# Half-width norm statistics finished on VectorE and GpSimd, with one weight-slab residual moved to GpSimd

A Trainium2 kernel in raw Bass, reviewed for correctness before it was run.

## The reference

~~~python
import math
import jax, jax.numpy as jnp
from jax import lax
import numpy as np
D_MODEL = 1024
BATCH = 1
SEQ = 512
DEPTH = 2
ATT_HEADS = 8
ATT_KV_HEADS = 2
HEAD_DIM = 64
WINDOW = 128
ROT_DIM = HEAD_DIM // 4
ROPE_THETA = 500000.0
SGU_GROUPS = 8
SGU_GROUP_DIM = 64
CHUNK = 128
CONV_WIDTH = 3
CONV_DIM = D_MODEL
D_FF = 2816
PLE_DIM = 256
N_EVEN = (DEPTH + 1) // 2
N_ODD = DEPTH // 2
ALPHA = (2 * DEPTH) ** 0.25
BETA = (8 * DEPTH) ** -0.25
LN_EPS = 1e-5
Q_W = ATT_HEADS * HEAD_DIM
KV_W = ATT_KV_HEADS * HEAD_DIM
SGU_W = SGU_GROUPS * SGU_GROUP_DIM
AB_IN = Q_W + 2 * KV_W + 2 * SGU_W
AB_OUT = Q_W + SGU_W
kernel_name = "hybrid_gmlp_swa_shortconv_deepnorm"
def layer_norm(x, g, b):
    xf = x.astype(jnp.float32)
    mu = jnp.mean(xf, axis=-1, keepdims=True)
    var = jnp.mean(jnp.square(xf - mu), axis=-1, keepdims=True)
    y = (xf - mu) * lax.rsqrt(var + LN_EPS)
    return (y * g.astype(jnp.float32) + b.astype(jnp.float32)).astype(x.dtype)
def swiglu(x, w_gate, w_up, w_down):
    return (jax.nn.silu(x @ w_gate) * (x @ w_up)) @ w_down
def partial_rotary(x, positions):
    half = ROT_DIM // 2
    inv = jnp.power(ROPE_THETA, -jnp.arange(half, dtype=jnp.float32) * (2.0 / ROT_DIM))
    ang = positions.astype(jnp.float32)[..., None] * inv
    cos = jnp.cos(ang)[:, :, None, :]
    sin = jnp.sin(ang)[:, :, None, :]
    xf = x.astype(jnp.float32)
    x1 = xf[..., :half]
    x2 = xf[..., half:ROT_DIM]
    rot = jnp.concatenate([x1 * cos - x2 * sin, x2 * cos + x1 * sin, xf[..., ROT_DIM:]], axis=-1)
    return rot.astype(x.dtype)
def sliding_window_sink_attention(q, k, v, sinks):
    b, s = q.shape[0], q.shape[1]
    nb = s // WINDOW
    g = ATT_HEADS // ATT_KV_HEADS
    qb = q.reshape(b, nb, WINDOW, ATT_KV_HEADS, g, HEAD_DIM)
    def band(t):
        tb = t.reshape(b, nb, WINDOW, ATT_KV_HEADS, HEAD_DIM)
        prev = jnp.pad(tb, ((0, 0), (1, 0), (0, 0), (0, 0), (0, 0)))[:, :-1]
        return jnp.concatenate([prev, tb], axis=2)
    kb, vb = band(k), band(v)
    scores = jnp.einsum('bnqhgd,bnkhd->bnhgqk', qb, kb).astype(jnp.float32) * (HEAD_DIM ** -0.5)
    qi = jnp.arange(WINDOW)[:, None]
    kj = jnp.arange(2 * WINDOW)[None, :]
    diff = qi + WINDOW - kj
    blk = jnp.arange(nb)[:, None, None]
    valid = (diff >= 0) & (diff < WINDOW) & (blk * WINDOW + kj - WINDOW >= 0)
    scores = jnp.where(valid[None, :, None, None], scores, -1e30)
    sink = jnp.broadcast_to(sinks.astype(jnp.float32).reshape(1, 1, ATT_KV_HEADS, g, 1, 1),
                            scores.shape[:-1] + (1,))
    probs = jax.nn.softmax(jnp.concatenate([scores, sink], axis=-1), axis=-1)[..., :-1]
    out = jnp.einsum('bnhgqk,bnkhd->bnqhgd', probs.astype(vb.dtype), vb)
    return out.reshape(b, s, ATT_HEADS * HEAD_DIM)
def chunked_sgu(u, v, ln_g, ln_b, w_s, b_s):
    b, s = u.shape[0], u.shape[1]
    nc = s // CHUNK
    u = jax.nn.gelu(u)
    v = layer_norm(jax.nn.gelu(v), ln_g, ln_b)
    vc = v.reshape(b, nc, CHUNK, SGU_GROUPS, SGU_GROUP_DIM)
    w = w_s * jnp.tril(jnp.ones((CHUNK, CHUNK), dtype=w_s.dtype))
    mixed = jnp.einsum('gts,bcsgd->bctgd', w, vc) + jnp.transpose(b_s)[None, None, :, :, None]
    return u * mixed.reshape(b, s, SGU_W)
def short_conv_mixer(x, w_in, conv_w, w_out):
    s = x.shape[1]
    gate_b, gate_c, z = jnp.split(x @ w_in, 3, axis=-1)
    zp = jnp.pad(gate_c * z, ((0, 0), (CONV_WIDTH - 1, 0), (0, 0)))
    y = conv_w[0] * zp[:, 0:s]
    for t in range(1, CONV_WIDTH):
        y = y + conv_w[t] * zp[:, t:t + s]
    return (gate_b * y) @ w_out
def setup_inputs(seed: int = 0) -> dict:
    key = jax.random.key(seed)
    ks = jax.random.split(key, 24)
    nrm = jax.random.normal
    f32 = jnp.float32
    x = nrm(ks[0], (BATCH, SEQ, D_MODEL), f32)
    p = nrm(ks[1], (DEPTH, BATCH, SEQ, PLE_DIM), f32)
    offset = jax.random.randint(ks[2], (BATCH, 1), 0, 4096, dtype=jnp.int32)
    positions = offset + jnp.arange(SEQ, dtype=jnp.int32)[None, :]
    ln_g = 1.0 + 0.02 * nrm(ks[3], (DEPTH, 3, D_MODEL), f32)
    ln_b = 0.02 * nrm(ks[4], (DEPTH, 3, D_MODEL), f32)
    ffn_w_gate = nrm(ks[5], (DEPTH, 2, D_MODEL, D_FF), f32) * D_MODEL ** -0.5
    ffn_w_up = nrm(ks[6], (DEPTH, 2, D_MODEL, D_FF), f32) * D_MODEL ** -0.5
    ffn_w_down = nrm(ks[7], (DEPTH, 2, D_FF, D_MODEL), f32) * (D_FF ** -0.5 * BETA)
    ab_w_in = nrm(ks[8], (N_EVEN, D_MODEL, AB_IN), f32) * D_MODEL ** -0.5
    ab_sinks = nrm(ks[9], (N_EVEN, ATT_HEADS), f32)
    sgu_ln_g = 1.0 + 0.02 * nrm(ks[10], (N_EVEN, SGU_W), f32)
    sgu_ln_b = 0.02 * nrm(ks[11], (N_EVEN, SGU_W), f32)
    sgu_w_s = nrm(ks[12], (N_EVEN, SGU_GROUPS, CHUNK, CHUNK), f32) * CHUNK ** -0.5
    sgu_b_s = 1.0 + 0.1 * nrm(ks[13], (N_EVEN, SGU_GROUPS, CHUNK), f32)
    ab_w_out = nrm(ks[14], (N_EVEN, AB_OUT, D_MODEL), f32) * (AB_OUT ** -0.5 * BETA)
    sc_w_in = nrm(ks[15], (N_ODD, D_MODEL, 3 * CONV_DIM), f32) * D_MODEL ** -0.5
    sc_conv_w = nrm(ks[16], (N_ODD, CONV_WIDTH, CONV_DIM), f32) * CONV_WIDTH ** -0.5
    sc_w_out = nrm(ks[17], (N_ODD, CONV_DIM, D_MODEL), f32) * (CONV_DIM ** -0.5 * BETA)
    ple_w_proj = nrm(ks[18], (DEPTH, PLE_DIM, D_MODEL), f32) * PLE_DIM ** -0.5
    ple_w_gate = nrm(ks[19], (DEPTH, D_MODEL, D_MODEL), f32) * D_MODEL ** -0.5
    return {"x": x, "p": p, "positions": positions, "ln_g": ln_g, "ln_b": ln_b,
            "ffn_w_gate": ffn_w_gate, "ffn_w_up": ffn_w_up, "ffn_w_down": ffn_w_down,
            "ab_w_in": ab_w_in, "ab_sinks": ab_sinks, "sgu_ln_g": sgu_ln_g, "sgu_ln_b": sgu_ln_b,
            "sgu_w_s": sgu_w_s, "sgu_b_s": sgu_b_s, "ab_w_out": ab_w_out,
            "sc_w_in": sc_w_in, "sc_conv_w": sc_conv_w, "sc_w_out": sc_w_out,
            "ple_w_proj": ple_w_proj, "ple_w_gate": ple_w_gate}
def reference(x, p, positions, ln_g, ln_b, ffn_w_gate, ffn_w_up, ffn_w_down,
              ab_w_in, ab_sinks, sgu_ln_g, sgu_ln_b, sgu_w_s, sgu_b_s, ab_w_out,
              sc_w_in, sc_conv_w, sc_w_out, ple_w_proj, ple_w_gate):
    b, s = x.shape[0], x.shape[1]
    g = ATT_HEADS // ATT_KV_HEADS
    splits = [Q_W, Q_W + KV_W, Q_W + 2 * KV_W, Q_W + 2 * KV_W + SGU_W]
    for i in range(DEPTH):
        ff1 = swiglu(x, ffn_w_gate[i, 0], ffn_w_up[i, 0], ffn_w_down[i, 0])
        x = layer_norm(ALPHA * x + 0.5 * ff1, ln_g[i, 0], ln_b[i, 0])
        j = i // 2
        if i % 2 == 0:
            h = x @ ab_w_in[j]
            q, k, v, su, sv = jnp.split(h, splits, axis=-1)
            q = partial_rotary(q.reshape(b, s, ATT_HEADS, HEAD_DIM), positions)
            q = q.reshape(b, s, ATT_KV_HEADS, g, HEAD_DIM)
            k = partial_rotary(k.reshape(b, s, ATT_KV_HEADS, HEAD_DIM), positions)
            v = v.reshape(b, s, ATT_KV_HEADS, HEAD_DIM)
            att = sliding_window_sink_attention(q, k, v, ab_sinks[j])
            sgu = chunked_sgu(su, sv, sgu_ln_g[j], sgu_ln_b[j], sgu_w_s[j], sgu_b_s[j])
            mix = jnp.concatenate([att, sgu], axis=-1) @ ab_w_out[j]
        else:
            mix = short_conv_mixer(x, sc_w_in[j], sc_conv_w[j], sc_w_out[j])
        x = layer_norm(ALPHA * x + mix, ln_g[i, 1], ln_b[i, 1])
        ff2 = swiglu(x, ffn_w_gate[i, 1], ffn_w_up[i, 1], ffn_w_down[i, 1])
        x = layer_norm(ALPHA * x + 0.5 * ff2, ln_g[i, 2], ln_b[i, 2])
        x = x + (p[i] @ ple_w_proj[i]) * jax.nn.sigmoid(x @ ple_w_gate[i])
    return x
_drawn_inputs = setup_inputs
def setup_inputs(seed=0):
    import zlib
    import numpy as np
    out = dict(_drawn_inputs(seed))
    spreads = {}
    factors = {'ab_sinks': 8.0, 'sgu_ln_g': 8.0, 'sgu_ln_b': 8.0, 'sgu_b_s': 3.789}
    for name, (base, spread) in spreads.items():
        noise = np.random.default_rng([zlib.crc32(name.encode()), seed]).standard_normal(out[name].shape)
        drawn = base * np.exp(spread * noise) if base else spread * noise
        out[name] = __import__('jax').numpy.asarray(drawn.astype(out[name].dtype))
    for name, factor in factors.items():
        out[name] = (out[name] * factor).astype(out[name].dtype)
    return out
~~~

## The kernel before

This version passed the check below.

Parts that the change does not touch are left out, as marked.

~~~python
from contextlib import ExitStack
import concourse.bass as bass
import numpy as np
from concourse import mybir
F32 = mybir.dt.float32
F32R = mybir.dt.float32r
I32 = mybir.dt.int32
ALU = mybir.AluOpType
ACT = mybir.ActivationFunctionType
AX = mybir.AxisListType
P = 128
T = 512
TH = T // 2
D = 1024
DT = D // P
DEPTH = 2
D_FF = 2816
FT = D_FF // P
FT_GROUPS = (8, 8, 6)
PLE_T = 256 // P
RING = 4
SLAB = 8 * P
HEADS, KV_HEADS, HEAD_DIM = 8, 2, 64
QT = HEADS * HEAD_DIM // P
BLOCKS = T // P
UNITS = BLOCKS * QT
STEPS = UNITS // 2 + 2
ROT_HALF = 8
ROPE_THETA = 500000.0
ALPHA = (2 * DEPTH) ** 0.25
LN_EPS = 1e-5
MASKED = 1e30
MAGIC = 1.5 * 2.0 ** 23
TWO_PI = 2 * np.pi
HEAD = 3
X_CHUNKS = ((0, 1), (1, 2), (2, 4), (4, 8))
PIECES = ((0, 2), (2, 4), (4, 8))
# ... lines 38 to 63 left out
def build_program(nc, xT, pT, positions, ln_gb, w_up, w_down8, w_down6, w_mix0, w_mix1, w_ple,
                  sinks, sgu_gb, sgu_wT, sgu_b, conv_w, consts, outT):
    FIRST, AUX_ONLY, N_SLABS = plan_slabs()
    def uses(n):
        return sum(1 for m in range(n % RING, n, RING) if m not in AUX_ONLY)
    ctx = ExitStack()
    with ctx:
        def sb(name, shape, dt=F32):
            return ctx.enter_context(nc.sbuf_tensor(name, shape, dt))
        def sem(name):
            return ctx.enter_context(nc.semaphore(name))
# ... lines 75 to 125 left out
        bank = [ctx.enter_context(nc.psum_tensor(f"bank{b}", [P, T], F32)) for b in range(8)]
# ... lines 127 to 132 left out
        hi_ready, lo_ready, slab_done = sem("hi_ready"), sem("lo_ready"), sem("slab_done")
        bank_read = [sem(f"bank_read{b}") for b in range(RING)]
        h_hi_ready, h_lo_ready = sem("h_hi_ready"), sem("h_lo_ready")
        x_hi_ready, x_lo_ready = sem("x_hi_ready"), sem("x_lo_ready")
        p_hi_ready, p_lo_ready = sem("p_hi_ready"), sem("p_lo_ready")
        const_ready = sem("const_ready")
        pool_chain, dve_chain, act_chain = sem("pool_chain"), sem("dve_chain"), sem("act_chain")
        square_ready, sums_ready = sem("square_ready"), sem("sums_ready")
        mean_ready, meansq_ready = sem("mean_ready"), sem("meansq_ready")
        mean2_ready = sem("mean2_ready")
        first_product, second_read, second_square = (
            sem("first_product"), sem("second_read"), sem("second_square"))
        first_normed, first_xf, first_hi, first_lo = (
            sem("first_normed"), sem("first_xf"), sem("first_hi"), sem("first_lo"))
        var_ready, std_ready, diag_ready = sem("var_ready"), sem("std_ready"), sem("diag_ready")
        spread_ready, normed_ready, xf_ready = sem("spread_ready"), sem("normed_ready"), sem("xf_ready")
        ple_done, ple_read, mixed_in = sem("ple_done"), sem("ple_read"), sem("mixed_in")
        angle_ready, table_ready = sem("angle_ready"), sem("table_ready")
        rot_done, rot_ready, in_phase_ready = sem("rot_done"), sem("rot_ready"), sem("in_phase_ready")
        v_turned, vz_ready = sem("v_turned"), sem("vz_ready")
        scores_done, scores_read, max_ready, exp_ready = (
            sem("scores_done"), sem("scores_read"), sem("max_ready"), sem("exp_ready"))
        probs_ready, turned, probsT_ready, pv_done = (
            sem("probs_ready"), sem("turned"), sem("probsT_ready"), sem("pv_done"))
        gelu_v, v_var, v_std, v_scaled, v_normed = (
# ... lines 158 to 173 left out
        X_OF = {"load": 0, (0, 0): 1, (0, 1): 2, (0, 2): 3, "ple": 4, (1, 0): 5, (1, 1): 6, (1, 2): 7}
        NORM_OF = {X_OF[layer, which]: 3 * layer + which for layer in range(DEPTH) for which in range(3)}
        WHOLE, FIRST_HALF, SECOND_HALF = None, 0, 1
        CHAIN = [5 * (norm // 3) + 2 * (norm % 3) for norm in range(3 * DEPTH)]
        def halved(layer, which):
            return 2 * layer + which
        def part_of(part, width=T):
            return slice(0, width) if part is WHOLE else slice(part * width // 2, (part + 1) * width // 2)
        def tile_part(buf, k, part):
            c = part_of(part)
            return buf[:, k * T + c.start:k * T + c.stop]
        def statistics_bank(which, part):
            if part is SECOND_HALF:
                return bank[5][:, 8 * which:8 * which + BLOCKS // 2]
            return bank[6 + which][:, part_of(part, BLOCKS)]
        def spread_bank(which, part):
            return bank[(4 if part is SECOND_HALF else 6) + which][:, part_of(part)]
        block = ctx.enter_context(nc.Block())
        @block.sync
        def _(sp):
            def load(n, src, i=0):
                s = n % RING
                if n >= RING:
                    sp.wait_ge(hi_ready, n - RING + 1 + RING * i)
                    sp.wait_ge(lo_ready, n - RING + 1 + RING * i)
                sp.dma_start(raw[:, s, 0:src.shape[-1]], src).then_inc(loaded[s], 16)
            def load_x(c):
                d0, d1 = X_CHUNKS[c]
                sp.dma_start(xf[:, d0 * T:d1 * T], xT[:, d0:d1, :].rearrange("p d t -> p (d t)")).then_inc(x_loaded[c], 16)
            def load_run(n, slabs, src_of):
                start = 0
                if n == 0:
                    load_x(0)
                    for c, (k0, k1) in enumerate(PIECES):
                        for j in range(HEAD):
                            signal = head_loaded[c][j] if c < 2 else loaded[j]
                            sp.dma_start(raw[:, j, k0 * P:k1 * P], src_of(j)[:, k0 * P:k1 * P]).then_inc(signal, 16)
                        load_x(c + 1)
                    load(HEAD, src_of(HEAD))
# ... lines 213 to 238 left out
            for d in range(DT):
                sp.wait_ge(mixed_in, DT + d + 1)
                sp.dma_start(outT[:, d, :], tile(xf, d)).then_inc(out_stored, 16)
            sp.wait_ge(out_stored, 16 * DT)
        @block.gpsimd
        def _(pool):
            nc.gpsimd.memset(mean_col[:, :], 1.0 / D).then_inc(const_ready, 1)
            nc.gpsimd.memset(ones[:, :], 1.0).then_inc(const_ready, 1)
            nc.gpsimd.memset(warm_rhs[:, :], 1.0).then_inc(const_ready, 1)
            nc.gpsimd.memset(eps[:, 0:1], LN_EPS).then_inc(const_ready, 1)
            nc.gpsimd.memset(eps[:, 1:2], 4 * LN_EPS).then_inc(const_ready, 1)
            def split_x(refresh, d, hi, lo, part=WHOLE):
                pool.wait_ge(x_hi_ready, DT * refresh + d + 1)
                if refresh == 0:
                    for c, (d0, _) in enumerate(X_CHUNKS):
                        if d == d0:
                            pool.wait_ge(x_loaded[c], 16)
                elif refresh != X_OF["ple"]:
                    pool.wait_ge(xf_ready, DT * NORM_OF[refresh] + d + 1)
                nc.gpsimd.tensor_tensor(tile_part(lo, d, part), tile_part(xf, d, part),
                                        tile_part(hi, d, part).bitcast(F32), ALU.subtract).then_inc(x_lo_ready, 1)
            for d in range(DT):
                split_x(0, d, a_hi, a_lo)
            nc.gpsimd.memset(kz, 0.0).then_inc(const_ready, 1)
            nc.gpsimd.memset(vz, 0.0).then_inc(const_ready, 1)
            nc.gpsimd.memset(mask, 0.0).then_inc(pool_chain, 1)
            pool.wait_ge(pool_chain, 1)
            nc.gpsimd.affine_select(out=mask[:, 0:P], in_=mask[:, 0:P], compare_op=ALU.is_gt, fill=MASKED,
                                    base=0, pattern=[[1, P]], channel_multiplier=-1).then_inc(const_ready, 1)
            nc.gpsimd.affine_select(out=mask[:, P:2 * P], in_=mask[:, P:2 * P], compare_op=ALU.is_ge,
                                    fill=MASKED, base=0, pattern=[[-1, P]],
                                    channel_multiplier=1).then_inc(const_ready, 1)
            pool.wait_ge(const_loaded, 16 * 8)
            spatial3 = spatial.rearrange("p (g t) -> p g t", g=8)
            nc.gpsimd.affine_select(out=spatial3, in_=spatial3, compare_op=ALU.is_ge, fill=0.0, base=0,
                                    pattern=[[0, 8], [1, P]], channel_multiplier=-1).then_inc(const_ready, 1)
            def norm_part(layer, which, hi, lo):
                if which < 2:
                    for d in range(DT):
                        done = DT * halved(layer, which) + d + 1
                        pool.wait_ge(first_hi, done)
                        pool.wait_ge(first_xf, done)
                        nc.gpsimd.tensor_tensor(tile_part(lo, d, FIRST_HALF), tile_part(xf, d, FIRST_HALF),
                                                tile_part(hi, d, FIRST_HALF).bitcast(F32),
                                                ALU.subtract).then_inc(first_lo, 1)
                for d in range(DT):
                    split_x(X_OF[layer, which], d, hi, lo, WHOLE if which == 2 else SECOND_HALF)
            def mixer_part():
                m0 = FIRST["mix", 0]
                pool.wait_ge(table_ready, 2)
                for r in (3, QT):
                    pool.wait_ge(bank_read[(m0 + r) % RING], uses(m0 + r) + 1)
                    nc.gpsimd.tensor_tensor(inner[:, r - 3, :], tile(q, r) if r < QT else square[:, 0, :], cos,
                                            ALU.mult).then_inc(in_phase_ready, 1)
                for tb in range(BLOCKS):
                    v = tile(v_act, tb)
                    pool.wait_ge(v_scaled, tb + 1)
                    nc.gpsimd.tensor_tensor(v, v, sgu_gain, ALU.mult).then_inc(pool_chain, 1)
                    pool.wait_ge(pool_chain, 2 + tb)
                    nc.gpsimd.tensor_tensor(v, v, sgu_bias, ALU.add).then_inc(v_normed, 1)
            for layer in range(DEPTH):
                x_hi, x_lo, o_hi, o_lo = (a_hi, a_lo, b_hi, b_lo) if layer == 0 else (b_hi, b_lo, a_hi, a_lo)
# ... lines 301 to 309 left out
        def _(act):
            def split_chunk(c):
                act.wait_ge(x_loaded[c], 16)
                for d in range(*X_CHUNKS[c]):
                    nc.scalar.activation(tile(a_hi, d), tile(xf, d), ACT.Copy).then_inc(x_hi_ready, 1)
            act.wait_ge(const_ready, 2)
            nc.scalar.activation(warm_tile[:, 0:1], mean_col[:, 0:1], ACT.Copy)
            split_chunk(0)
            for c, (k0, k1) in enumerate(PIECES):
                for j in range(HEAD):
                    act.wait_ge(head_loaded[c][j] if c < 2 else loaded[j], 16)
                    nc.scalar.activation(w_hi[:, j, k0 * P:k1 * P], raw[:, j, k0 * P:k1 * P],
                                         ACT.Copy).then_inc(head_hi if c < 2 else hi_ready, 1)
                split_chunk(c + 1)
            act.wait_ge(loaded[HEAD], 16)
            nc.scalar.activation(w_hi[:, HEAD, :], raw[:, HEAD, :], ACT.Copy).then_inc(hi_ready, 1)
            act.dma_start(ident_rot[:, :], consts).then_inc(const_loaded, 16)
            act.dma_start(gb[:, :], ln_gb).then_inc(const_loaded, 16)
# ... lines 328 to 335 left out
            def refill(n, i=0):
                m = n + RING
                if m < N_SLABS:
                    act.wait_ge(loaded[m % RING], 16 * (m // RING + 1) + 16 * i)
                    nc.scalar.activation(w_hi[:, m % RING, :], raw[:, m % RING, :], ACT.Copy).then_inc(hi_ready, 1)
            act.wait_ge(const_ready, 5)
            warm(ACT.Silu)
            def up_pair(n, jj, h_tile, i=0):
# ... lines 344 to 348 left out
                refill(n + 1, i)
                act.wait_ge(bank_read[(n + 1) % RING], uses(n + 1) + 1 + i)
                nc.scalar.activation(h_tile, inner[:, jj, :], ACT.Copy).then_inc(h_hi_ready, 1)
            def ffn(layer, half, o_hi):
# ... lines 353 to 579 left out
        def _(dve):
# ... lines 581 to 585 left out
            def refill(n, i=0):
                m = n + RING
                if m < N_SLABS:
                    dve.wait_ge(hi_ready, m + 1 + RING * i)
                    nc.vector.tensor_tensor(w_lo[:, m % RING, :], raw[:, m % RING, :],
                                            w_hi[:, m % RING, :].bitcast(F32), ALU.subtract).then_inc(lo_ready, 1)
            for c, (k0, k1) in enumerate(PIECES):
                for j in range(HEAD):
                    if c < 2:
                        dve.wait_ge(head_hi, HEAD * c + j + 1)
                    else:
                        dve.wait_ge(hi_ready, j + 1)
                    part = slice(k0 * P, k1 * P)
                    nc.vector.tensor_tensor(w_lo[:, j, part], raw[:, j, part], w_hi[:, j, part].bitcast(F32),
                                            ALU.subtract).then_inc(head_lo if c < 2 else lo_ready, 1)
            refill(HEAD - RING)
            def up_pair(n, jj, split, o_hi, o_lo, k, i=0):
                refill(n, i)
                dve.wait_ge(bank_read[n % RING], uses(n) + 1 + i)
                dve.wait_ge(slab_done, n + 2 + RING * i)
                b = (n + 1) % RING
# ... lines 607 to 610 left out
                nc.vector.tensor_tensor(tile(o_lo, k), inner[:, jj, :], tile(o_hi, k).bitcast(F32),
                                        ALU.subtract).then_inc(h_lo_ready, 1)
            def add_into(z, product, first, scale):
                if first:
# ... lines 615 to 621 left out
            def angles():
# ... lines 623 to 638 left out
                link(nc.vector.scalar_tensor_tensor(out=turns, in0=ang, scalar=-1.0, in1=ang,
                                                    op0=ALU.mult, op1=ALU.max))
                nc.vector.tensor_scalar(turns, turns, -1.0, float(np.pi / 2), ALU.mult, ALU.add).then_inc(angle_ready, 1)
            def ffn(layer, half, o_hi, o_lo):
                for g, ft in enumerate(FT_GROUPS):
# ... lines 644 to 654 left out
                        angles()
                    if half == 1 and g == 0:
                        dve.wait_ge(p_hi_ready, layer + 1)
                        nc.vector.tensor_tensor(p_lo[:, :], p_raw, p_hi[:, :].bitcast(F32),
                                                ALU.subtract).then_inc(p_lo_ready, 1)
            def final_products(norm, n0, first, scale, part):
                for d in range(DT):
                    z = tile(xf, d)
                    if d == DT - 1 and part is FIRST_HALF:
                        dve.wait_ge(first_product, halved(norm // 3, norm % 3) + 1)
                        b = (n0 + d) % RING
                        add_into(z[:, 0:TH], bank[b][:, 0:TH], first, scale).then_inc(bank_read[b], 1)
                        refill(n0 + DT - 2)
                        continue
                    add_product(n0 + d, z, first, scale)
                    if 1 <= d < DT - 1:
                        dve.wait_ge(bank_read[(n0 + d) % RING], uses(n0 + d) + 1)
                        nc.vector.tensor_tensor(sum_z[:, :], tile(xf, 0) if d == 1 else sum_z[:, :], z,
                                                ALU.add).then_inc(sums_ready, 1)
                        dve.wait_ge(square_ready, DT * norm + d + 1)
                        nc.vector.tensor_tensor(sum_q[:, :], square[:, 0, :] if d == 1 else sum_q[:, :],
                                                square[:, d % 2, :], ALU.add).then_inc(sums_ready, 1)
                    if d < (DT - 2 if part is FIRST_HALF else DT - 1):
                        refill(n0 + d)
            def columns_of(first_column, part):
                c = part_of(part, BLOCKS)
                return small[:, first_column + c.start:first_column + c.stop]
            def diagonal(which, col, part):
                dst = square[:, which, part_of(part)]
                blocks = BLOCKS if part is WHOLE else BLOCKS // 2
# ... lines 685 to 689 left out
            def variance(norm, part):
                c = CHAIN[norm] + (part or 0)
                mean, mean2, var = (columns_of(first, part) for first in (16, 0, 4))
                dve.wait_ge(mean_ready, c + 1)
                if part is SECOND_HALF:
                    dve.wait_ge(meansq_ready, c + 1)
                link(nc.vector.tensor_copy(mean, statistics_bank(0, part)))
                nc.vector.tensor_tensor(mean2, mean, mean, ALU.mult).then_inc(mean2_ready, 1)
                diagonal(0, mean, part)
                dve.wait_ge(mean2_ready, c + 1)
                dve.wait_ge(meansq_ready, c + 1)
                nc.vector.tensor_tensor(var, statistics_bank(1, part), mean2, ALU.subtract).then_inc(var_ready, 1)
            def inverse_deviation(norm, part):
                c = CHAIN[norm] + (part or 0)
# ... lines 704 to 707 left out
            def norm_tile(norm, d, part, xf_signal, xf_count, signal):
# ... lines 709 to 717 left out
                nc.vector.tensor_tensor(t, t, spread_bank(1, part), ALU.mult).then_inc(signal, 1)
            def normalise(layer, which, n7):
                norm = 3 * layer + which
                variance(norm, WHOLE)
# ... lines 722 to 728 left out
            def normalise_halves(layer, which, n7, first, scale):
                norm, hn = 3 * layer + which, halved(layer, which)
                variance(norm, FIRST_HALF)
                inverse_deviation(norm, FIRST_HALF)
                dve.wait_ge(slab_done, n7 + 1)
                add_into(tile(xf, DT - 1)[:, TH:T], bank[4][:, TH:T], first, scale).then_inc(second_read, 1)
                for d in range(DT):
                    norm_tile(norm, d, FIRST_HALF, first_xf, hn * DT, first_normed)
                    if d == 1:
                        variance(norm, SECOND_HALF)
                    if d == 4:
                        inverse_deviation(norm, SECOND_HALF)
                for d in range(DT):
                    norm_tile(norm, d, SECOND_HALF, xf_ready, norm * DT, normed_ready)
                    if d == 2:
                        refill(n7)
            def attention_mixer(o_hi, o_lo):
                m0, h0 = FIRST["mix", 0], H_BEFORE["mix", 0]
                def rotate(r, src):
                    b = bank[4 + r % 2]
                    if r < 3:
                        dve.wait_ge(bank_read[(m0 + r) % RING], uses(m0 + r) + 1)
                        in_phase = temp[:, 0, :]
                        link(nc.vector.tensor_tensor(in_phase, src, cos, ALU.mult))
                    else:
                        dve.wait_ge(in_phase_ready, r - 2)
                        in_phase = inner[:, r - 3, :]
                    dve.wait_ge(rot_done, r + 1)
                    link(nc.vector.tensor_tensor(temp[:, 1, :], b[:, :], sin, ALU.mult))
                    if r < QT:
                        nc.vector.tensor_tensor(src, in_phase, temp[:, 1, :], ALU.add).then_inc(rot_ready, 1)
                        dve.wait_ge(rot_ready, r + 1)
                    else:
                        for g in range(2):
                            rows = slice(g * HEAD_DIM, (g + 1) * HEAD_DIM)
                            nc.vector.tensor_tensor(kz[rows, g * T:(g + 1) * T], in_phase[rows, :],
                                                    temp[rows, 1, :], ALU.add).then_inc(rot_ready, 1)
                def mask_and_max(u):
                    par, j = u % 2, u % QT
# ... lines 768 to 771 left out
                    nc.vector.scalar_tensor_tensor(
                        out=view, in0=src, scalar=-HEAD_DIM ** -0.5,
                        in1=mask[:, lo:2 * P].unsqueeze(1).broadcast_to([P, 2, 2 * P - lo]),
                        op0=ALU.mult, op1=ALU.add).then_inc(scores_read, 1)
                    dve.wait_ge(scores_read, u + 1)
                    link(nc.vector.tensor_reduce(sm[:, par, 0:2], view, AX.X, ALU.min))
                    ns = nsink[:, 2 * j:2 * j + 2]
                    link(nc.vector.tensor_tensor(sm[:, par, 2:4], sm[:, par, 0:2], ns, ALU.min))
                    nc.vector.tensor_tensor(sm[:, par, 4:6], sm[:, par, 2:4], ns, ALU.subtract).then_inc(max_ready, 1)
                def normalise_probs(u):
                    par = u % 2
# ... lines 783 to 793 left out
                def att_out(n):
# ... lines 795 to 798 left out
                    nc.vector.tensor_tensor(lo, bank[7][:, :].rearrange("p (j t) -> p j t", j=QT),
                                            hi.bitcast(F32), ALU.subtract).then_inc(h_lo_ready, 1)
                link(nc.vector.tensor_scalar(nsink[:, :], nsink[:, :], -1.0, None, ALU.mult))
                dve.wait_ge(const_ready, 10)
                dve.wait_ge(table_ready, 2)
                for j in range(3):
# ... lines 805 to 812 left out
                def spatial(j):
                    for cp in range(2):
                        dve.wait_ge(spatial_done, 2 * j + cp + 1)
                        for g in range(2):
# ... lines 817 to 819 left out
                            bias = spatial_bias[rows, j * P:(j + 1) * P].unsqueeze(1).broadcast_to([HEAD_DIM, 2, P])
                            nc.vector.tensor_tensor(dst, src, bias, ALU.add).then_inc(spatial_read, 1)
                    dve.wait_ge(spatial_read, 4 * j + 4)
                    dve.wait_ge(gelu_u, j + 1)
# ... lines 824 to 864 left out
            def conv_mixer(o_hi, o_lo):
# ... lines 866 to 898 left out
                with dve.Fori(0, DT // RING) as i:
                    for j in range(RING):
# ... lines 901 to 907 left out
                        nc.vector.tensor_tensor(tile(o_lo, k), inner[:, j % 2, :], tile(o_hi, k).bitcast(F32),
                                                ALU.subtract).then_inc(h_lo_ready, 1)
            def ple_gates(layer):
                n0 = FIRST["ple_gate", layer]
                for d in range(DT):
                    n = n0 + d
                    dve.wait_ge(bank_read[n % RING], uses(n) + 1)
                    if d == 0:
                        dve.wait_ge(ple_read, DT * (layer + 1))
                    link(nc.vector.tensor_tensor(temp[:, d % 2, :], tile(ple, d), gate[:, d % 2, :], ALU.mult))
                    nc.vector.tensor_tensor(tile(xf, d), tile(xf, d), temp[:, d % 2, :],
                                            ALU.add).then_inc(mixed_in, 1)
                    refill(n)
            for layer in range(DEPTH):
# ... lines 922 to 936 left out
        def _(pe):
            X_SPLIT, H_SPLIT = (x_hi_ready, x_lo_ready), (h_hi_ready, h_lo_ready)
# ... lines 939 to 942 left out
            def wait_slab(n, i=0):
                pe.wait_ge(lo_ready, n + 1 + RING * i)
                if uses(n) > 0:
                    pe.wait_ge(bank_read[n % RING], uses(n) + i)
            def slab(n, hi, lo, tiles=DT, i=0, ready=None, midway=None):
                wait_slab(n, i)
                for k in range(tiles):
# ... lines 950 to 955 left out
                last.then_inc(slab_done, 1)
            def slabs_by_tile(n, signals, ready, hi, lo, hooks={}, part=WHOLE):
                cols = part_of(part)
                for m in range(n, n + HEAD):
                    if n > 0 and part is not SECOND_HALF:
                        wait_slab(m)
                for k in range(DT + 1):
                    if n == 0 and k == PIECES[1][0]:
                        pe.wait_ge(head_lo, 2 * HEAD)
                    if n == 0 and k == PIECES[2][0]:
                        pe.wait_ge(lo_ready, HEAD)
                    if k in hooks:
                        hooks[k]()
# ... lines 969 to 980 left out
                            s, c = m % RING, slice((k - 1) * P, k * P)
                            last = nc.tensor.matmul(bank[s][:, cols], w_hi[:, s, c], tile_part(lo, k - 1, part),
                                                    start=False, stop=(k == DT))
                            if k == DT and part is not FIRST_HALF:
                                last.then_inc(slab_done, 1)
            def slabs_by_half(layer, which, n, hi, lo):
                norm, refresh = 3 * layer + which, X_OF[layer, which]
                m = n + HEAD
                def filler(weights, x_part, part, k, start=False, stop=False):
                    return nc.tensor.matmul(bank[m % RING][:, part_of(part)], weights[:, m % RING, k * P:(k + 1) * P],
                                            tile_part(x_part, k, part), start=start, stop=stop)
                def step(k):
                    if k == 4:
                        spread(norm, 0, SECOND_HALF)
                    if k == 6:
                        spread(norm, 1, SECOND_HALF)
                    if k == 1:
                        pe.wait_ge(hi_ready, m + 1)
                        pe.wait_ge(bank_read[m % RING], uses(m))
                    if k > 0:
                        filler(w_hi, hi, FIRST_HALF, k - 1, start=(k == 1))
                    if k > 1:
                        filler(w_hi, lo, FIRST_HALF, k - 2)
                slabs_by_tile(n, (first_hi, first_lo), lambda k: DT * halved(layer, which) + k + 1, hi, lo,
                              {k: (lambda k=k: step(k)) for k in range(1, DT + 1)}, FIRST_HALF)
                filler(w_hi, lo, FIRST_HALF, DT - 1)
                slabs_by_tile(n, X_SPLIT, lambda k: DT * refresh + k + 1, hi, lo, {}, SECOND_HALF)
                pe.wait_ge(lo_ready, m + 1)
                for k in range(DT):
                    filler(w_lo, hi, FIRST_HALF, k, stop=(k == DT - 1))
# ... lines 1011 to 1015 left out
            def ffn(layer, half, refresh, x, o):
                for g, ft in enumerate(FT_GROUPS):
# ... lines 1018 to 1034 left out
                        continue
                    with pe.Fori(0, DT // RING) as i:
                        for j in range(RING):
                            slab(n + j, *o, tiles=ft, i=i, ready=(lambda k: h + k + 1) if j == 0 else None)
            def add_statistics(src, which, part, start, stop):
                cols = part_of(part)
                for tb in range((cols.stop - cols.start) // P):
                    c = cols.start + tb * P
                    last = nc.tensor.matmul(statistics_bank(which, part)[:, tb:tb + 1], src[:, c:c + P],
                                            mean_col[:, 0:1], start=start and tb == 0, stop=stop,
                                            skip_group_check=True)
                return last
            def add_sums(norm, part):
                pe.wait_ge(const_ready, 5)
                pe.wait_ge(sums_ready, 12 * norm + 12)
                add_statistics(sum_z[:, :], 0, part, True, False)
                add_statistics(sum_q[:, :], 1, part, part is not SECOND_HALF, False)
            def finish_mean(norm, n7, part):
                if part is SECOND_HALF:
                    pe.wait_ge(second_read, halved(norm // 3, norm % 3) + 1)
                else:
                    pe.wait_ge(bank_read[n7 % RING], uses(n7) + 1)
                add_statistics(tile(xf, DT - 1), 0, part, False, True).then_inc(mean_ready, 1)
            def finish_meansq(norm, part):
                if part is SECOND_HALF:
                    pe.wait_ge(second_square, halved(norm // 3, norm % 3) + 1)
                else:
                    pe.wait_ge(square_ready, DT * (norm + 1))
                add_statistics(square[:, 1, :], 1, part, False, True).then_inc(meansq_ready, 1)
            def spread(norm, which, part=WHOLE):
                pe.wait_ge(diag_ready, 2 * (CHAIN[norm] + (part or 0)) + which + 1)
                nc.tensor.matmul(spread_bank(which, part), ones[:, :], square[:, which, part_of(part)],
                                 start=True, stop=True).then_inc(spread_ready, 1)
            def keep_warm(count, n):
                pe.wait_ge(bank_read[n % RING], uses(n) + 1)
                for _ in range(count):
                    nc.tensor.matmul(bank[n % RING][:, :], warm_rhs[:, 0:P], warm_rhs[:, :], start=True, stop=True)
            def last_slab(norm, n7, hi, lo, tiles=DT):
                slab(n7, hi, lo, tiles=tiles, midway=lambda: add_sums(norm, WHOLE))
            def last_slab_halves(norm, n7, hi, lo, tiles=DT):
                wait_slab(n7)
                hooks = {(1, 1): lambda: add_sums(norm, FIRST_HALF),
                         (1, 2): lambda: finish_mean(norm, n7, FIRST_HALF),
                         (1, 3): lambda: finish_meansq(norm, FIRST_HALF),
                         (1, tiles - 1): lambda: spread(norm, 0, FIRST_HALF)}
                for part, b in ((FIRST_HALF, n7 % RING), (SECOND_HALF, 4)):
                    for k in range(tiles):
                        if (part, k) in hooks:
                            hooks[part, k]()
                        last = three_passes(bank[b][:, part_of(part)], n7 % RING, slice(k * P, (k + 1) * P),
                                            tile_part(hi, k, part), tile_part(lo, k, part), k == 0, k == tiles - 1)
                    last.then_inc(first_product if part == FIRST_HALF else slab_done, 1)
                spread(norm, 1, FIRST_HALF)
                add_sums(norm, SECOND_HALF)
                finish_mean(norm, n7, SECOND_HALF)
                finish_meansq(norm, SECOND_HALF)
                keep_warm(1, n7 - 1)
            def final_slabs(norm, n, hi, lo, tiles, ready, part):
                for j in range(DT - 1):
                    slab(n + j, hi, lo, tiles=tiles, ready=ready if j == 0 else None)
                (last_slab if part is WHOLE else last_slab_halves)(norm, n + DT - 1, hi, lo, tiles)
            def attention_mixer(x, o):
                m0, h0 = FIRST["mix", 0], H_BEFORE["mix", 0]
                vz4 = vz.rearrange("p (g n c) -> p g n c", g=2, n=BLOCKS)
                def rotate(r):
                    n = m0 + r
                    pe.wait_ge(bank_read[n % RING], uses(n) + 1)
                    if r >= 2:
                        pe.wait_ge(rot_ready, r - 1)
                    src = tile(q, r) if r < QT else square[:, 0, :]
                    nc.tensor.matmul(bank[4 + r % 2][:, :], rotT, src, start=True, stop=True).then_inc(rot_done, 1)
                def turn_v():
                    pe.wait_ge(bank_read[(m0 + 5) % RING], uses(m0 + 5) + 1)
                    for n in range(BLOCKS):
                        last = nc.tensor.transpose(bank[6][:, n * P:(n + 1) * P], gate[:, 0, n * P:(n + 1) * P], ident)
                    last.then_inc(v_turned, 1)
                def sgu_v_slab(r):
                    n = m0 + 6 + r
                    if r == 0:
                        for tb in range(BLOCKS):
                            pe.wait_ge(bank_read[(n + tb) % RING], uses(n + tb))
                    pe.wait_ge(lo_ready, n + 1)
                    for kk in range(2):
                        k = 2 * r + kk
# ... lines 1119 to 1212 left out
            def ple_products(layer, half_slab, p):
                n = FIRST["ple_proj", layer] + half_slab
                c = 4 * half_slab + p
                if p == 0:
                    pe.wait_ge(lo_ready, n + 1)
                    pe.wait_ge(p_lo_ready, layer + 1)
                done = DT * layer + c
                if done >= 2:
                    pe.wait_ge(ple_read, done - 1)
                for k in range(PLE_T):
                    last = three_passes(bank[4 + c % 2][:, :], n % RING,
                                        slice((2 * p + k) * P, (2 * p + k + 1) * P), tile(p_hi, k), tile(p_lo, k), k == 0, k == PLE_T - 1)
                last.then_inc(slab_done if p == 3 else ple_done, 1)
            for layer in range(DEPTH):
                a, b = ((a_hi, a_lo), (b_hi, b_lo)) if layer == 0 else ((b_hi, b_lo), (a_hi, a_lo))
                ffn(layer, 0, 0 if layer == 0 else X_OF["ple"], a, b)
                (attention_mixer if layer == 0 else conv_mixer)(a, b)
                ffn(layer, 1, None, a, b)
                norm = 3 * layer + 2
                ple_products(layer, 0, 0)
                finish_mean(norm, FIRST["ple_proj", layer] - 1, WHOLE)
                finish_meansq(norm, WHOLE)
                ple_products(layer, 0, 1)
                spread(norm, 0)
                ple_products(layer, 0, 2)
                spread(norm, 1)
                ple_products(layer, 0, 3)
                ple_products(layer, 1, 0)
                ple_products(layer, 1, 1)
                n = FIRST["ple_gate", layer]
                slabs_by_tile(n, X_SPLIT, lambda k: DT * X_OF[layer, 2] + k + 1, *a,
                              {1: lambda: ple_products(layer, 1, 2), 4: lambda: ple_products(layer, 1, 3)})
                for d in range(3, DT):
                    slab(n + d, *a)
# ... lines 1247 to 1256 left out
def kernel(x, p, positions, ln_g, ln_b, ffn_w_gate, ffn_w_up, ffn_w_down, ab_w_in, ab_sinks, sgu_ln_g,
# ... lines 1258 to 1313 left out
    for name, a in arrays.items():
        a = np.ascontiguousarray(a)
        feed[name] = a
        args.append(nc.dram_tensor(name, a.shape, mybir.dt.from_np(a.dtype), kind="ExternalInput").ap())
    args.append(nc.dram_tensor("outT", (P, DT, T), F32, kind="ExternalOutput").ap())
# ... lines 1319 to 1322 left out
~~~

## The change

The change shortens the serial stretch around the split layer norms. The last tile's contribution to the running sums is now added on VectorE for the first half and on GpSimd for the second half. TensorE then needs one short group of statistics matmuls per half and statistic, where it used to need two accumulating ones. GpSimd also takes over the low-part subtraction for the slab refilled just before the norm, and the warm-up and statistics matmuls are moved so that TensorE waits less.

~~~diff
--- before.py
+++ after.py
@@ -141,8 +141,9 @@
         mean_ready, meansq_ready = sem("mean_ready"), sem("meansq_ready")
         mean2_ready = sem("mean2_ready")
         first_product, second_read, second_square = (
             sem("first_product"), sem("second_read"), sem("second_square"))
+        first_sums, second_sums = sem("first_sums"), sem("second_sums")
         first_normed, first_xf, first_hi, first_lo = (
             sem("first_normed"), sem("first_xf"), sem("first_hi"), sem("first_lo"))
         var_ready, std_ready, diag_ready = sem("var_ready"), sem("std_ready"), sem("diag_ready")
         spread_ready, normed_ready, xf_ready = sem("spread_ready"), sem("normed_ready"), sem("xf_ready")
@@ -271,10 +272,24 @@
             pool.wait_ge(const_loaded, 16 * 8)
             spatial3 = spatial.rearrange("p (g t) -> p g t", g=8)
             nc.gpsimd.affine_select(out=spatial3, in_=spatial3, compare_op=ALU.is_ge, fill=0.0, base=0,
                                     pattern=[[0, 8], [1, P]], channel_multiplier=-1).then_inc(const_ready, 1)
+            def beside_norm(layer, which, n7):
+                m, norm, hn = n7 - 1 + RING, 3 * layer + which, halved(layer, which)
+                pool.wait_ge(hi_ready, m + 1)
+                pool.wait_ge(lo_ready, m)
+                nc.gpsimd.tensor_tensor(w_lo[:, m % RING, :], raw[:, m % RING, :],
+                                        w_hi[:, m % RING, :].bitcast(F32), ALU.subtract).then_inc(lo_ready, 1)
+                pool.wait_ge(sums_ready, 12 * norm + 12)
+                pool.wait_ge(second_read, hn + 1)
+                nc.gpsimd.tensor_tensor(sum_z[:, TH:T], sum_z[:, TH:T], tile(xf, DT - 1)[:, TH:T],
+                                        ALU.add).then_inc(second_sums, 1)
+                pool.wait_ge(second_square, hn + 1)
+                nc.gpsimd.tensor_tensor(sum_q[:, TH:T], sum_q[:, TH:T], square[:, 1, TH:T],
+                                        ALU.add).then_inc(second_sums, 1)
             def norm_part(layer, which, hi, lo):
                 if which < 2:
+                    beside_norm(layer, which, FIRST["mix", layer] - 1 if which == 0 else FIRST["up", layer, 1, 0] - 1)
                     for d in range(DT):
                         done = DT * halved(layer, which) + d + 1
                         pool.wait_ge(first_hi, done)
                         pool.wait_ge(first_xf, done)
@@ -663,9 +678,15 @@
                     if d == DT - 1 and part is FIRST_HALF:
                         dve.wait_ge(first_product, halved(norm // 3, norm % 3) + 1)
                         b = (n0 + d) % RING
                         add_into(z[:, 0:TH], bank[b][:, 0:TH], first, scale).then_inc(bank_read[b], 1)
-                        refill(n0 + DT - 2)
+                        dve.wait_ge(bank_read[b], uses(n0 + d) + 1)
+                        dve.wait_ge(sums_ready, 12 * norm + 12)
+                        nc.vector.tensor_tensor(sum_z[:, 0:TH], sum_z[:, 0:TH], z[:, 0:TH],
+                                                ALU.add).then_inc(first_sums, 1)
+                        dve.wait_ge(square_ready, DT * norm + d + 1)
+                        nc.vector.tensor_tensor(sum_q[:, 0:TH], sum_q[:, 0:TH], square[:, 1, 0:TH],
+                                                ALU.add).then_inc(first_sums, 1)
                         continue
                     add_product(n0 + d, z, first, scale)
                     if 1 <= d < DT - 1:
                         dve.wait_ge(bank_read[(n0 + d) % RING], uses(n0 + d) + 1)
@@ -740,8 +761,9 @@
                         inverse_deviation(norm, SECOND_HALF)
                 for d in range(DT):
                     norm_tile(norm, d, SECOND_HALF, xf_ready, norm * DT, normed_ready)
                     if d == 2:
+                        dve.wait_ge(lo_ready, n7 + RING)
                         refill(n7)
             def attention_mixer(o_hi, o_lo):
                 m0, h0 = FIRST["mix", 0], H_BEFORE["mix", 0]
                 def rotate(r, src):
@@ -989,8 +1011,10 @@
                 def filler(weights, x_part, part, k, start=False, stop=False):
                     return nc.tensor.matmul(bank[m % RING][:, part_of(part)], weights[:, m % RING, k * P:(k + 1) * P],
                                             tile_part(x_part, k, part), start=start, stop=stop)
                 def step(k):
+                    if k == 1:
+                        half_sums(norm, 1, SECOND_HALF)
                     if k == 4:
                         spread(norm, 0, SECOND_HALF)
                     if k == 6:
                         spread(norm, 1, SECOND_HALF)
@@ -1043,25 +1067,24 @@
                     last = nc.tensor.matmul(statistics_bank(which, part)[:, tb:tb + 1], src[:, c:c + P],
                                             mean_col[:, 0:1], start=start and tb == 0, stop=stop,
                                             skip_group_check=True)
                 return last
-            def add_sums(norm, part):
+            def add_sums(norm):
                 pe.wait_ge(const_ready, 5)
                 pe.wait_ge(sums_ready, 12 * norm + 12)
-                add_statistics(sum_z[:, :], 0, part, True, False)
-                add_statistics(sum_q[:, :], 1, part, part is not SECOND_HALF, False)
-            def finish_mean(norm, n7, part):
-                if part is SECOND_HALF:
-                    pe.wait_ge(second_read, halved(norm // 3, norm % 3) + 1)
-                else:
-                    pe.wait_ge(bank_read[n7 % RING], uses(n7) + 1)
-                add_statistics(tile(xf, DT - 1), 0, part, False, True).then_inc(mean_ready, 1)
-            def finish_meansq(norm, part):
-                if part is SECOND_HALF:
-                    pe.wait_ge(second_square, halved(norm // 3, norm % 3) + 1)
-                else:
-                    pe.wait_ge(square_ready, DT * (norm + 1))
-                add_statistics(square[:, 1, :], 1, part, False, True).then_inc(meansq_ready, 1)
+                add_statistics(sum_z[:, :], 0, WHOLE, True, False)
+                add_statistics(sum_q[:, :], 1, WHOLE, True, False)
+            def finish_sums(norm, n7):
+                pe.wait_ge(bank_read[n7 % RING], uses(n7) + 1)
+                add_statistics(tile(xf, DT - 1), 0, WHOLE, False, True).then_inc(mean_ready, 1)
+                pe.wait_ge(square_ready, DT * (norm + 1))
+                add_statistics(square[:, 1, :], 1, WHOLE, False, True).then_inc(meansq_ready, 1)
+            def half_sums(norm, which, part):
+                pe.wait_ge(const_ready, 5)
+                pe.wait_ge(first_sums if part == FIRST_HALF else second_sums,
+                           2 * halved(norm // 3, norm % 3) + which + 1)
+                add_statistics((sum_z, sum_q)[which][:, :], which, part, True,
+                               True).then_inc((mean_ready, meansq_ready)[which], 1)
             def spread(norm, which, part=WHOLE):
                 pe.wait_ge(diag_ready, 2 * (CHAIN[norm] + (part or 0)) + which + 1)
                 nc.tensor.matmul(spread_bank(which, part), ones[:, :], square[:, which, part_of(part)],
                                  start=True, stop=True).then_inc(spread_ready, 1)
@@ -1069,27 +1092,28 @@
                 pe.wait_ge(bank_read[n % RING], uses(n) + 1)
                 for _ in range(count):
                     nc.tensor.matmul(bank[n % RING][:, :], warm_rhs[:, 0:P], warm_rhs[:, :], start=True, stop=True)
             def last_slab(norm, n7, hi, lo, tiles=DT):
-                slab(n7, hi, lo, tiles=tiles, midway=lambda: add_sums(norm, WHOLE))
+                slab(n7, hi, lo, tiles=tiles, midway=lambda: add_sums(norm))
             def last_slab_halves(norm, n7, hi, lo, tiles=DT):
                 wait_slab(n7)
-                hooks = {(1, 1): lambda: add_sums(norm, FIRST_HALF),
-                         (1, 2): lambda: finish_mean(norm, n7, FIRST_HALF),
-                         (1, 3): lambda: finish_meansq(norm, FIRST_HALF),
-                         (1, tiles - 1): lambda: spread(norm, 0, FIRST_HALF)}
+                hooks = {(1, 3): lambda: half_sums(norm, 0, FIRST_HALF),
+                         (1, 4): lambda: half_sums(norm, 1, FIRST_HALF)}
+                if tiles == DT:
+                    hooks[1, tiles - 1] = lambda: spread(norm, 0, FIRST_HALF)
                 for part, b in ((FIRST_HALF, n7 % RING), (SECOND_HALF, 4)):
                     for k in range(tiles):
                         if (part, k) in hooks:
                             hooks[part, k]()
                         last = three_passes(bank[b][:, part_of(part)], n7 % RING, slice(k * P, (k + 1) * P),
                                             tile_part(hi, k, part), tile_part(lo, k, part), k == 0, k == tiles - 1)
                     last.then_inc(first_product if part == FIRST_HALF else slab_done, 1)
+                if tiles < DT:
+                    spread(norm, 0, FIRST_HALF)
+                keep_warm(1, n7 - 1)
                 spread(norm, 1, FIRST_HALF)
-                add_sums(norm, SECOND_HALF)
-                finish_mean(norm, n7, SECOND_HALF)
-                finish_meansq(norm, SECOND_HALF)
                 keep_warm(1, n7 - 1)
+                half_sums(norm, 0, SECOND_HALF)
             def final_slabs(norm, n, hi, lo, tiles, ready, part):
                 for j in range(DT - 1):
                     slab(n + j, hi, lo, tiles=tiles, ready=ready if j == 0 else None)
                 (last_slab if part is WHOLE else last_slab_halves)(norm, n + DT - 1, hi, lo, tiles)
@@ -1229,10 +1253,9 @@
                 (attention_mixer if layer == 0 else conv_mixer)(a, b)
                 ffn(layer, 1, None, a, b)
                 norm = 3 * layer + 2
                 ple_products(layer, 0, 0)
-                finish_mean(norm, FIRST["ple_proj", layer] - 1, WHOLE)
-                finish_meansq(norm, WHOLE)
+                finish_sums(norm, FIRST["ple_proj", layer] - 1)
                 ple_products(layer, 0, 1)
                 spread(norm, 0)
                 ple_products(layer, 0, 2)
                 spread(norm, 1)
~~~

## The check

The check is the build for the chip, then a run in the instruction-level simulator with its race detector on. The run must end, and the outputs must be finite and agree with the reference within bounds. The ways it can end:

A. it passes
B. a data race: two accesses to the same memory (SBUF, PSUM or DRAM) that nothing orders, a PSUM bank conflict among them
C. a semaphore race: a wait that different increments can meet, or an increment or clear that is not ordered with a wait and can change what the wait sees
D. deadlock or hang: instructions wait on each other for ever, whether the build finds the cycle, the simulator stops, or the run times out
E. NaN or inf turns up in an output or on the way
F. wrong values: finite, but they differ from the reference by more than the check allows
G. a read of memory that was never written or still holds another tile's data, or an access out of bounds
H. the build refuses the kernel: no space, an operand or instruction that the hardware rules do not allow, or a check of the builder such as low-precision accumulation
I. the chip stops the program with an error

## The review, before the run

**`lo_ready` now has two incrementing engines; this place deserves the least trust.** In `final_products`, VectorE refills `n0+0` to `n0+5`, so its last increment is for slab `n0+9`. With `n7 = n0+7`, that slab is `n7+2` and the count is `n7+3`.
- GpSimd has `m = n7+3`, waits `lo_ready >= m`, and raises it to `n7+4`.
- VectorE's next refill is `refill(n7)`, slab `n7+4`, behind `dve.wait_ge(lo_ready, n7 + RING)`.
- The increments form a strict chain, so no wait can be met by the wrong one.

**`w_lo[:, m % RING]` reuse.** The slot last held slab `n7-1`. VectorE used to be ordered behind that slab's matmuls by its own `add_product`. GpSimd relies on `hi_ready >= m+1`. ScalarE raises that only after overwriting the matching `w_hi` slot, which already requires those matmuls to be over. The wait also covers the load of `raw`. The next raw load into the slot waits for `lo_ready >= m+1`. The ScalarE wait is in omitted lines but is unchanged.

**`sum_z`, `sum_q`.**
- First half: VectorE waits `sums_ready >= 12*norm+12`, its own `bank_read`, and `square_ready >= DT*norm+8`.
- Second half: GpSimd waits the same `sums_ready`, then `second_read` and `second_square`.
- The columns `0:TH` and `TH:T` are disjoint, and `add_statistics` reads only the columns of its part.
- The next norm's overwrite follows `mean_ready` and `meansq_ready`, which follow all these accesses.

**`square[:, 1, :]`.** `diagonal(1, ...)` overwrites it after `meansq_ready`, which follows `first_sums` or `second_sums`. Both new readers are therefore finished.

**Counts.** `first_sums` and `second_sums` rise by two per halved norm, and `half_sums` waits for `2*hn+which+1`. `mean_ready` and `meansq_ready` still rise once per half, matching `CHAIN[norm] + part`.

**PSUM.** First-half statistics use banks 6 and 7; both second-half statistics share bank 5, columns 0–1 and 8–9.
- Each group starts on `tb == 0`, and the second column overwrites because its bit is clear.
- The second `start=True` in bank 5 clears bits but not data (the Trainium skill, "PSUM — Partial Sum Buffer"), and the mean group there is already closed.
- VectorE could collide if it read the mean during the mean-square write. `variance` waits for `meansq_ready` first when the part is `SECOND_HALF`.
- `spread` into banks 4 to 7 still follows `diag_ready`.
- Both `keep_warm` calls write bank `(n7-1) % RING` after its `bank_read`. Its next tenant comes later on the same engine.

**Deadlock.** The doubtful move is `half_sums(norm, 1, SECOND_HALF)` inside `step(1)`.
- VectorE blocks in `variance(norm, SECOND_HALF)` after normalising tiles 0 and 1.
- TensorE reaches hook 1 after tile 0, and the hook precedes the waits for tile 1. That needs `first_hi` for tile 0 and `lo_ready` up to `n7+4`, which GpSimd raised early.
- In `step(1)` the statistics come before the filler's `hi_ready` wait.
- A cycle would need ScalarE to wait for the second variance before copying tile 0. The code shown gives no reason for that.
- VectorE's new `square_ready` wait adds no cycle: the old first-half `meansq_ready` needed the same square before `second_read`.
- GpSimd's `hi_ready` is one VectorE used to await before the variance, so ScalarE gives it without needing later work.

**Hooks.** With six tiles, `(1,3)` and `(1,4)` exist and spread 0 moves after the slab. With eight tiles it sits at `(1,7)`. Each spread is issued once, in the old order.

**Other.** `finish_sums` repeats the old whole-width sequence. GpSimd touches no PSUM, and its operations work partition by partition with no read of its own fresh output. GpSimd already does the same kind of subtraction in `split_x`. Adding the last tile in fp32 before the mean matmul changes rounding only slightly. The remaining exposure is the omitted ScalarE order and the `FIRST["up", layer, 1, 0]` key.

Chances: A 82%, B 5%, C 4%, D 4%, E 0.5%, F 2%, G 0.5%, H 1.5%, I 0.5%.
Forecast: A

## The result

The version passed the check.

## Which parts matter

Each of these was run through the same check:

- the change without its part at lines 275 to 667 (from `def norm_part(layer, which, hi, lo):`) of the kernel before: deadlocked ("DeadlockException: Deadlock detected! / simulate(): machine quiescent with 23 timeline(s) still parked — deadlock: /   core 0 I-1617: parked on SemWait { wait: SyncWait { sync_type: semaphore, id: 147, ant_name: Some("first_hi"), wait_mode: sem_ge_imm, wait_value: Some(1), wait_reg: None }, receive_overhead_ns: 8 }")

## Why

The version passed with the race detector on. That run met none of the listed failures; the lines below say what most plausibly kept them away.

**Producers and waiters of the half sums.** `half_sums` waits for `2 * halved(...) + which + 1` on `first_sums` or `second_sums`. Each halved norm raises each semaphore exactly twice, the `sum_z` add first and the `sum_q` add second, so the counts match. One run tested this link: without the part at lines 275 to 667, the kernel deadlocked.

In code order, TensorE's first wait on the absent producer is hook `(1, 3)` of `last_slab_halves`, before any wait on `first_hi` in `slabs_by_tile`. VectorE then waits on `mean_ready` in `variance(norm, FIRST_HALF)`, so no tile is normalised. The reported timeline waits for `first_hi` at 1. That value fits GpSimd's wait for `d = 0` of the first norm in `norm_part`. The GpSimd wait is a consequence; the missing `first_sums` increment is the likely cause.

**Where `beside_norm` stands.** On GpSimd it comes before the loop that waits on `first_hi`. VectorE normalises tiles 0 and 1, then stops in `variance(norm, SECOND_HALF)` until both second-half statistics exist, and these need `second_sums`. Had the call followed the loop, GpSimd would hold the `second_sums` increments behind waits for later tiles. VectorE would hold those tiles behind statistics that need `second_sums`, which closes a cycle. Not run.

**`half_sums(norm, 1, SECOND_HALF)` in `step(1)`.** TensorE reaches it after tile 0, which VectorE has already normalised. It runs before the filler's `hi_ready` wait. A hook at index 3 or later would sit behind tile 2, which VectorE normalises only after that statistic. Not run.

**`lo_ready` with two incrementing engines.** VectorE's last refill before the change of hands is `refill(n7 - 2)`, which splits slab `n7+2` and brings the count to `n7+3`. GpSimd waits for `m = n7+3` and raises it to `n7+4`. VectorE then passes `dve.wait_ge(lo_ready, n7 + RING)` before splitting slab `n7+4`.

If GpSimd dropped its `pool.wait_ge(lo_ready, m)`, its `hi_ready >= m+1` wait should still keep its increment behind VectorE's split of slab `n7+2`: ScalarE raises that count after waiting for VectorE's `bank_read` of slab `n7-1`, which VectorE issues after that split. Not run. VectorE's own wait may also be covered through `second_sums`, since GpSimd issues those adds after the subtraction. Whether it could be dropped was not run.

**Shared buffers.** VectorE adds into columns `0:TH`, GpSimd into `TH:T`, and `add_statistics` reads only its part's columns. Both engines wait for `sums_ready >= 12 * norm + 12`. VectorE also waits for its own `bank_read` before reading back `z`. The next writes to these columns follow `mean_ready` and `meansq_ready`.

**Bank 5.** Mean and mean-square of the second half share it, and the second group starts after the first has closed, so clearing the written-bits loses no sum. `variance` waits for `meansq_ready` before reading the mean there, which keeps VectorE off the bank while TensorE writes it.

**Not settled.** No run isolates the `lo_ready` hand-over, the hook positions or the second `keep_warm`. The order that protects the `w_lo` slot from slab `n7-1`'s matmuls passes through ScalarE lines that are left out. That it holds is known only from the pass.

## On a chip

The Trainium skill, "SBUF — State Buffer", says a VectorE instruction with two SBUF inputs and a GpSimd instruction that reads SBUF contend for a shared port pair held as an exclusive lock. The new GpSimd adds can therefore delay VectorE, and a pass on values shows nothing about the time saved. No chip run is shown, so agreement on hardware is also open.

## The review in hindsight

The forecast of A was right. The step that decided it was working the counts with numbers: `n7+3`, then `n7+4`, then VectorE's wait for `n7 + RING`, so two engines share `lo_ready` without either increment passing for the other. The second was tracing `step(1)`: tile 0 suffices to reach the hook, and the hook precedes the waits for tile 1.

One statement was firmer than the visible code allows. The review says ScalarE's overwrite of the `w_hi` slot "already requires those matmuls to be over", while the printed ScalarE `refill` waits only on `loaded`. The review did say that the wait lies in omitted lines, and the pass bears it out.

The deadlock section followed TensorE and VectorE but did not say that `beside_norm` must precede GpSimd's own `first_hi` loop. That placement also keeps the cycle open.

## What to carry to other kernels

When partial sums move to other engines, match each new wait to a producer and count both: the run without the producers ended in a deadlock, reported here on a semaphore downstream of the likely cause. Trace such a report back in code order to the first wait that has no increment. When one counting semaphore gains a second incrementing engine and waits take counts in between, check that each engine's increment follows the other's last one, by its own wait or through other engines' waits. When two accumulation groups share a PSUM bank, check that the first has issued its last matmul before the second starts, that they write different columns, and that no other engine touches the bank meanwhile; the start clears bits and not data (the Trainium skill, "PSUM — Partial Sum Buffer").
